# A change to a kernel

A Trainium2 kernel in raw Bass. Each change is traced through the code before it is run; then its result is given, and at the end why.

## The inputs

From the reference program:

~~~python
D_MODEL = 1024
BATCH = 1
SEQ = 512
DEPTH = 2
D_MIX = D_MODEL
D_LRU = D_MIX // 2
H_LRU = 8
LRU_BLK = D_LRU // H_LRU
CONV_W = 4
LRU_C = 8.0
D_NSA = D_MIX - D_LRU
HEAD_DIM = 64
N_HEADS = D_NSA // HEAD_DIM
N_KV = 2
GROUP = N_HEADS // N_KV
KV_W = N_KV * HEAD_DIM
CMP_LEN = 32
CMP_STRIDE = 16
CMP_HID = 256
SLC_BLK = 64
SLC_TOPK = 16
WINDOW = 512
WIN_QBLK = 128
SLC_QBLK = 64
ROPE_THETA = 10000.0
EPS = 1e-6
NEG = -1e30
FORCE_BONUS = 1e4
SCALE = HEAD_DIM ** -0.5
D_IN = 2 * D_LRU + 2 * D_NSA + 6 * KV_W + 3 * N_HEADS
kernel_name = 'hymba_griffin_nsa_hybrid'
F32 = jnp.float32
_drawn_inputs = setup_inputs
def setup_inputs(seed: int = 0) -> dict:
    key = jax.random.key(seed)
    ks = jax.random.split(key, 20)
    nrm = lambda k, shape, scale: jax.random.normal(k, shape, dtype=F32) * scale
    u = jax.random.uniform(ks[7], (DEPTH, D_LRU), dtype=F32, minval=0.9, maxval=0.999)
    a0 = u ** (1.0 / LRU_C)
    return {
        'x': nrm(ks[0], (BATCH, SEQ, D_MODEL), 1.0),
        'norm_g': 1.0 + nrm(ks[1], (DEPTH, D_MODEL), 0.02),
        'w_in': nrm(ks[2], (DEPTH, D_MODEL, D_IN), D_MODEL ** -0.5),
        'conv_w': nrm(ks[3], (DEPTH, CONV_W, D_LRU), CONV_W ** -0.5),
        'conv_b': nrm(ks[4], (DEPTH, D_LRU), 0.02),
        'lru_wa': nrm(ks[5], (DEPTH, H_LRU, LRU_BLK, LRU_BLK), LRU_BLK ** -0.5),
        'lru_ba': nrm(ks[6], (DEPTH, D_LRU), 0.02),
        'lru_wi': nrm(ks[8], (DEPTH, H_LRU, LRU_BLK, LRU_BLK), LRU_BLK ** -0.5),
        'lru_bi': nrm(ks[9], (DEPTH, D_LRU), 0.02),
        'lru_lambda': jnp.log(a0) - jnp.log1p(-a0),
        'cmp_pos_k': nrm(ks[10], (DEPTH, CMP_LEN, HEAD_DIM), 0.1),
        'cmp_pos_v': nrm(ks[11], (DEPTH, CMP_LEN, HEAD_DIM), 0.1),
        'cmp_k_w1': nrm(ks[12], (DEPTH, CMP_LEN * HEAD_DIM, CMP_HID), (CMP_LEN * HEAD_DIM) ** -0.5),
        'cmp_k_w2': nrm(ks[13], (DEPTH, CMP_HID, HEAD_DIM), CMP_HID ** -0.5),
        'cmp_v_w1': nrm(ks[14], (DEPTH, CMP_LEN * HEAD_DIM, CMP_HID), (CMP_LEN * HEAD_DIM) ** -0.5),
        'cmp_v_w2': nrm(ks[15], (DEPTH, CMP_HID, HEAD_DIM), CMP_HID ** -0.5),
        'w_out': nrm(ks[16], (DEPTH, D_MIX, D_MODEL), D_MIX ** -0.5),
        'final_g': 1.0 + nrm(ks[17], (D_MODEL,), 0.02),
    }
def setup_inputs(seed=0):
    import zlib
    import numpy as np
    out = dict(_drawn_inputs(seed))
    spreads = {}
    factors = {'norm_g': 4.944,
     'lru_ba': 8.0,
     'lru_bi': 8.0,
     'cmp_pos_k': 8.0,
     'cmp_pos_v': 3.366,
     'final_g': 2.875}
    for name, (base, spread) in spreads.items():
        noise = np.random.default_rng([zlib.crc32(name.encode()), seed]).standard_normal(out[name].shape)
        drawn = base * np.exp(spread * noise) if base else spread * noise
        out[name] = __import__('jax').numpy.asarray(drawn.astype(out[name].dtype))
    for name, factor in factors.items():
        out[name] = (out[name] * factor).astype(out[name].dtype)
    return out
~~~

## The kernel

This version passes the check below. Parts that the changes do not touch are left out, as marked.

~~~python
from contextlib import ExitStack
import numpy as np
import concourse.bass as bass
from concourse import mybir
F32, F32R, BF16 = mybir.dt.float32, mybir.dt.float32r, mybir.dt.bfloat16
ALU, ACT, AX = mybir.AluOpType, mybir.ActivationFunctionType, mybir.AxisListType
P = 128
D_MODEL, SEQ, DEPTH = 1024, 512, 2
D_LRU = D_NSA = 512
LRU_BLK, CONV_W = 64, 4
HD, N_KV, GROUP = 64, 2, 4
CMP_LEN, CMP_STRIDE, CMP_HID = 32, 16, 256
EPS, BIG = 1e-6, 1e30
KT = D_MODEL // P
TT = SEQ // P
CT = D_LRU // P
NC = SEQ // CMP_STRIDE - CMP_LEN // CMP_STRIDE + 1
NPAIR = CMP_LEN // 2
NCOL = N_KV * NC + 1
HT = CMP_HID // P
COL_U, COL_GL, COL_Q, COL_GN = 0, 512, 1024, 1536
COL_KC, COL_VC, COL_KS, COL_VS, COL_KW, COL_VW, COL_GATE = 2048, 2176, 2304, 2432, 2560, 2688, 2816
N_GATE = 24
PG, PFG, PCW, PCB, PBA, PBI, PLAM, NPAR = 0, 16, 24, 56, 64, 72, 80, 88
N_STAGE, N_RING, N_PT, N_E = 3, 2, 4, 3
FILL = {0: ("gn1",), 1: ("gn2",), 2: ("gn3",)}
def schedule():
    s = []
    for l in range(DEPTH):
        def z(*names):
            s.extend(("Z", l, name) for name in names)
        def c1(kv, *parts):
            s.extend(("C1", l, kv, part) for part in parts)
        z("gl0", "gl1", "kc")
        s.append(("FLAT", l, 0))
        z("vc")
        c1(0, 0, 1)
        z("u0")
        c1(0, 2, 3)
        s.append(("SILU", l, 0))
        z("u1")
        s.extend([("HID", l, 0), ("FLAT", l, 1), ("GATES", l, 0)])
        z("gl2")
        c1(1, 0, 1)
        s.append(("GATES", l, 1))
        z("gl3")
        c1(1, 2, 3)
        s.append(("SILU", l, 1))
        z("ks")
        s.extend([("HID", l, 1), ("LRU", l, 0)])
        z("u2")
        s.append(("ROPE", l, "ks"))
        z("kw")
        s.extend([("LOW", l, "ks"), ("GATES", l, 2)])
        z("u3")
        s.append(("ROPE", l, "kw"))
        z("q0")
        s.extend([("LOW", l, "kw"), ("GATES", l, 3)])
        z("vs")
        s.append(("LRU", l, 1))
        s.append(("ROPE", l, "q0"))
        z("q1")
        s.extend([("LOW", l, "q0"), ("TURN", l, "vs")])
        z("vw")
        s.append(("ROPE", l, "q1"))
        z("q2")
        s.extend([("LOW", l, "q1"), ("TURN", l, "vw")])
        z("gate")
        s.append(("ROPE", l, "q2"))
        z("q3")
        s.extend([("LOW", l, "q2"), ("TURN", l, "gate")])
        z("gn0")
        s.extend([("ROPE", l, "q3"), ("LOW", l, "q3")])
        n = 0
        for i in reversed(range(TT)):
            for b in range(2):
                for pair in range(2):
                    s.append(("UNIT", l, (i, b, pair), FILL.get(n, ())))
                    n += 1
                    if n == 3:
                        s.append(("CSOFT", l))
        s.append(("UNIT", l, None, ()))
        s += [("OUT", l, m) for m in range(KT)]
        s.append(("NORM", l))
    s.append(("FINAL",))
    return s
def stem(name):
    return name.rstrip("0123")
class Plan:
    def __init__(self, sched):
        self.split = []
        self.z = [(("X", m), "dve") for m in range(KT)]
        self.aux = [("params", "dve"), ("pos", "dve"), (("ss", -1), "dve"), (("rb", -1), "act")]
        self.e = []
        last = None
        for st in sched:
            k = st[0]
            if k in ("Z", "OUT"):
                self.chunk(st)
                if k == "Z" and stem(st[2]) != "u":
                    self.e.append(st[1:])
            elif k == "GATES":
                self.z += [((*st, "a"), "act"), ((*st, "i"), "act")]
            elif k == "C1" and st[3] == 3:
                self.aux.append((("C1", st[1], st[2]), "dve"))
            elif k == "HID":
                self.aux.append((st, "dve"))
            elif k == "TURN":
                self.aux.append((st, "act"))
            elif k == "ROPE" and stem(st[2]) == "q":
                self.aux.append((st, "dve"))
            elif k == "UNIT":
                for name in st[3]:
                    self.chunk(("Z", st[1], name))
                    self.e.append((st[1], name))
                if last and last[1:] == (1, 1):
                    self.e.append((st[1], f"y{last[0]}"))
                last = st[2]
            elif k == "NORM":
                self.aux += [(("ss", st[1]), "dve"), (("rb", st[1]), "act")]
            elif k == "FINAL":
                self.z += [(("F", m), "tok") for m in range(KT)]
        self.loads, n = self.split[:N_RING], N_RING
        for st in sched:
            if st[0] == "C1":
                self.loads.append(st)
            steps = self.steps_ahead(st)
            self.loads += self.split[n:n + steps]
            n += steps
        self.split_no = {key: n for n, key in enumerate(self.split)}
        self.load_no = {key: n for n, key in enumerate(self.loads)}
        self.z_no = {key: n for n, (key, _) in enumerate(self.z)}
        self.aux_no = {key: n for n, (key, _) in enumerate(self.aux)}
        self.e_no = {key: n for n, key in enumerate(self.e)}
        self.rope = [st[1:] for st in sched if st[0] == "ROPE"]
        self.rope_no = {key: n for n, key in enumerate(self.rope)}
        self.units = [(st[1], *st[2]) for st in sched if st[0] == "UNIT" and st[2]]
        self.unit_no = {key: n for n, key in enumerate(self.units)}
        self.turns, self.first_turn = 0, {}
        for key in self.units:
            self.first_turn[key] = self.turns
            self.turns += self.turns_of(key)
        self.silus, self.ropes, n_silu, n_rope = {}, {}, 0, 0
        for st in sched:
            names = st[2:] if st[0] == "Z" else st[3] if st[0] == "UNIT" else ()
            for name in names:
                if stem(name) in ("gl", "gn"):
                    self.silus[(st[1], name)], self.ropes[(st[1], name)] = n_silu, n_rope
                    n_silu += 1
            if st[0] == "ROPE":
                self.silus[st], self.ropes[st] = n_silu, n_rope
                n_rope += 1
        self.staged_at, count = {}, [0] * N_STAGE
        for n, key in enumerate(self.loads):
            count[n % N_STAGE] += 16 * self.pieces(key)
            self.staged_at[key] = count[n % N_STAGE]
    def chunk(self, st):
        self.split.append(st)
        self.z.append((st, "out" if st[0] == "OUT" else "dve"))
    @staticmethod
    def steps_ahead(st):
        return 1 if st[0] in ("Z", "OUT") else len(st[3]) if st[0] == "UNIT" else 0
    @staticmethod
    def turns_of(key):
        _, i, b, _ = key
        return i + 1 + (b == 1)
    @staticmethod
    def unit_order(turns):
        order = [("S", 0), ("S", 1), ("S", 2)]
        for k in range(turns + 1):
            if k < turns:
                order.append(("T", k))
            if k == 0:
                order.append(("S", 3))
            if 1 <= k <= turns:
                order.append(("W", k - 1))
        return order
    @staticmethod
    def pieces(key):
        if key[0] == "OUT":
            return 3
        return 2 if key[0] == "Z" and stem(key[2]) in ("q", "gn", "gate") else 1
    def freed(self, uses, n):
        who = uses[n][1]
        return who, sum(w == who for _, w in uses[:n + 1])
def hybrid_trunk(nc, x, norm_g, w_in, conv_w, conv_b, lru_wa, lru_ba, lru_wi, lru_bi, lru_lambda,
                 cmp_pos_k, cmp_pos_v, cmp_k_w1, cmp_k_w2, cmp_v_w1, cmp_v_w2, w_out, final_g,
                 rope_cos, rope_sin, out):
    sched = schedule()
    plan = Plan(sched)
    split_no, load_no, z_no, aux_no, e_no = plan.split_no, plan.load_no, plan.z_no, plan.aux_no, plan.e_no
    rope_no, unit_no, first_turn = plan.rope_no, plan.unit_no, plan.first_turn
    ctx = ExitStack()
    with ctx:
        def sb(name, shape, dt=F32):
            return ctx.enter_context(nc.sbuf_tensor(name, shape, dt))
        def sem(name):
            return ctx.enter_context(nc.semaphore(name))
        def psum(name, n):
            return [ctx.enter_context(nc.psum_tensor(f"{name}{k}", [P, SEQ], F32)) for k in range(n)]
        xT = sb("xT", [P, KT, SEQ])
        h_hi, h_lo = sb("h_hi", [P, KT, SEQ], F32R), sb("h_lo", [P, KT, SEQ], F32R)
        y_hi, y_lo = sb("y_hi", [P, KT, SEQ], F32R), sb("y_lo", [P, KT, SEQ], F32R)
        stage = sb("stage", [P, N_STAGE, KT * P])
        w_hi, w_lo = sb("w_hi", [P, N_RING, KT * P], F32R), sb("w_lo", [P, N_RING, KT * P], F32R)
        probs = sb("probs", [P, 8, SEQ])
        probsT = sb("probsT", [P, N_PT, SEQ])
        q_st = sb("q_st", [P, 8, SEQ], F32R)
        k_st = sb("k_st", [P, 2, N_KV, 2, SEQ], F32R)
        v_sb = sb("v_sb", [P, 2, TT, P])
        silu_g = sb("silu_g", [P, 4, SEQ])
        cosT, sinT = sb("cosT", [P, SEQ]), sb("sinT", [P, SEQ])
        ident, ones = sb("ident", [P, P]), sb("ones", [P, P])
        ident_b, causal_b = sb("ident_b", [P, P], BF16), sb("causal_b", [P, P], BF16)
        E = sb("E", [P, N_E, SEQ])
        swp = sb("swp", [P, SEQ])
        rstd = sb("rstd", [P, SEQ])
        upad = sb("upad", [P, SEQ + CONV_W - 1])
        cmpb = sb("cmpb", [P, NPAIR * NCOL])
        bd = sb("bd", [P, CT, 2, P])
        w2 = sb("w2", [P, 2, HT, HD])
        par, posT = sb("par", [P, NPAR]), sb("posT", [P, 2, DEPTH, NPAIR])
        hb, hid = sb("hb", [P, HT, NCOL]), sb("hid", [P, HT, NCOL - 1])
        kc_bd, vc_sb = sb("kc_bd", [P, N_KV * NC]), sb("vc_sb", [NC, N_KV, HD])
        mask_c, row_ok = sb("mask_c", [P, TT, NC]), sb("row_ok", [P, TT])
        gates = sb("gates", [P, TT, N_GATE])
        mn, rs, coef = sb("mn", [P, 2, 4]), sb("rs", [P, 2, 4]), sb("coef", [P, 2, 4])
        mnc, rsc = sb("mnc", [P, TT, 8]), sb("rsc", [P, TT, 8])
        soft = sb("soft", [P, 5, 8])
        nsp, psp = sb("nsp", [P, 8]), sb("psp", [P, 8])
        hba, hbi = sb("hba", [P, 8]), sb("hbi", [P, 8])
        ms, mhalf, rt = sb("ms", [P, TT]), sb("mhalf", [P, TT]), sb("rt", [P, TT])
        par_row, pos_row = E[:, 0, 0:P], E[:, 0, P:2 * P]
        flat = cmpb[:, :].rearrange("p (j c) -> p j c", c=NCOL)
        sc = cmpb[:, 0:TT * 8 * NC].rearrange("p (i h c) -> p i h c", i=TT, c=NC)
        x_tok = probs[:, :, :].rearrange("p (t a) n -> p t (a n)", t=TT)
        sq_tmp, sq_acc = swp, upad[:, CONV_W - 1:]
        diag = probs[:, 0, :]
        UC, A = [probs[:, 0, :], probs[:, 1, :]], [probs[:, 2, :], probs[:, 3, :]]
        M, IU = [probs[:, 4, :], probs[:, 5, :]], [probs[:, 6, :], probs[:, 7, :]]
        THR, THI, TH, SQ = (probsT[:, n, :] for n in range(4))
        z_ps, s_ps, t_ps = psum("z_ps", 2), psum("s_ps", 2), psum("t_ps", 2)
        (o_ps,), (a_ps,) = psum("o_ps", 1), psum("a_ps", 1)
        s_ps.append(a_ps)
        x_in, par_in, tab_in, small_in = sem("x_in"), sem("par_in"), sem("tab_in"), sem("small_in")
        staged = [sem(f"staged{k}") for k in range(N_STAGE)]
        stored = sem("stored")
        hi_split, lo_pool, lo_dve, cmp_used = sem("hi_split"), sem("lo_pool"), sem("lo_dve"), sem("cmp_used")
        z_full, z_dve, z_act = sem("z_full"), sem("z_dve"), sem("z_act")
        a_full, a_dve, a_act = sem("a_full"), sem("a_dve"), sem("a_act")
        s_full, t_full = sem("s_full"), sem("t_full")
        dve_link, pool_link = sem("dve_link"), sem("pool_link")
        first_consts = sem("first_consts")
        consts, lam_ok, exp_lam, lru_par = sem("consts"), sem("lam_ok"), sem("exp_lam"), sem("lru_par")
        x_new, h_hi_ok, h_lo_ok = sem("x_new"), sem("h_hi_ok"), sem("h_lo_ok")
        squared, sq_added, root_ok, diag_ok = sem("squared"), sem("sq_added"), sem("root_ok"), sem("diag_ok")
        gate_tanh, silu_ok = sem("gate_tanh"), sem("silu_ok")
        conv_ok, a_ok, th_ok, sq_ok, m_ok, root_m = sem("conv_ok"), sem("a_ok"), sem("th_ok"), sem("sq_ok"), sem("m_ok"), sem("root_m")
        ylru_ok, ylru_hi, ylru_lo = sem("ylru_ok"), sem("ylru_hi"), sem("ylru_lo")
        flat_ok, hid_in, hid_tanh, hid_ok = sem("flat_ok"), sem("hid_in"), sem("hid_tanh"), sem("hid_ok")
        rot_ok, rope_hi, rope_lo = sem("rot_ok"), sem("rope_hi"), sem("rope_lo")
        cs_sub, cs_exp, cs_ok = sem("cs_sub"), sem("cs_exp"), sem("cs_ok")
        min_ok, exp_ok, p_ok, pt_act, pt_dve, pv_done = sem("min_ok"), sem("exp_ok"), sem("p_ok"), sem("pt_act"), sem("pt_dve"), sem("pv_done")
        ynsa_ok, ynsa_hi, ynsa_lo = sem("ynsa_ok"), sem("ynsa_hi"), sem("ynsa_lo")
        fin_ok, tok_ok = sem("fin_ok"), sem("tok_ok")
        z_free, a_free = {"dve": z_dve, "act": z_act, "out": x_new, "tok": tok_ok}, {"dve": a_dve, "act": a_act}
        N_CONST = 8
        def wait_z(eng, key):
            n = z_no[key]
            if n >= 2:
                who, count = plan.freed(plan.z, n - 2)
                eng.wait_ge(z_free[who], count)
        def wait_aux(eng, key):
            n = aux_no[key]
            if n >= 1:
                who, count = plan.freed(plan.aux, n - 1)
                eng.wait_ge(a_free[who], count)
        def z_bank(key):
            return z_ps[z_no[key] % 2]
        def e_slot(key):
            return E[:, e_no[key] % N_E, :]
        def stage_of(key):
            return stage[:, load_no[key] % N_STAGE, :]
        def units_before(l):
            return 4 * TT * l
        def turns_before(l):
            return plan.turns // DEPTH * l
        def wait_low(eng, n):
            is_out = plan.split[n][0] == "OUT"
            count = sum((key[0] == "OUT") == is_out for key in plan.split[:n + 1])
            eng.wait_ge(lo_dve if is_out else lo_pool, count)
        def head(unit, j):
            return GROUP * (j // 2) + 2 * unit[3] + j % 2
        def wait_turned(eng, n):
            eng.wait_ge(pt_dve if n % 2 else pt_act, n // 2 + 1)
        def chunk_done(n):
            return z_no[plan.split[n]] + 1
        block = ctx.enter_context(nc.Block())
        @block.sync
        def _(sync):
# ... lines 301 to 314 left out
            def load(n):
                key = plan.loads[n]
                if n >= N_STAGE:
                    old = plan.loads[n - N_STAGE]
                    if old[0] == "C1":
                        if old[3] == 3:
                            sync.wait_ge(a_full, aux_no[old[:3]] + 1)
                        else:
                            sync.wait_ge(cmp_used, 3 * (2 * old[1] + old[2]) + old[3] + 1)
# ... lines 324 to 345 left out
                if stem(name) in ("q", "gn"):
                    at = (COL_Q if stem(name) == "q" else COL_GN) + int(name[-1]) * HD
                    for g in range(N_KV):
                        src = w[:, :, at + g * GROUP * HD:at + g * GROUP * HD + HD]
                        sync.dma_start(dst[:, :, g * HD:(g + 1) * HD], src).then_inc(done, 16)
                elif name == "gate":
                    sync.dma_start(dst[:, :, 0:N_GATE], w[:, :, COL_GATE:COL_GATE + N_GATE]).then_inc(done, 16)
                    sync.dma_start(dst[:, :, N_GATE:P], w[:, :, COL_GATE - P + N_GATE:COL_GATE]).then_inc(done, 16)
# ... lines 354 to 358 left out
            def small_weights(l):
                if l == 0:
                    sync.wait_ge(consts, N_CONST)
                else:
                    sync.wait_ge(z_full, z_no[("GATES", l - 1, CT - 1, "i")] + 1)
                    sync.wait_ge(a_dve, plan.freed(plan.aux, aux_no[("HID", l - 1, 1)])[1])
                for ab, w in enumerate((lru_wa, lru_wi)):
                    for h in range(2):
                        sync.dma_start(bd[h * HD:(h + 1) * HD, :, ab, h * HD:(h + 1) * HD],
                                       w[l].rearrange("(t h) i j -> h i t j", h=2)[h]).then_inc(small_in, 16)
                for kv, w in enumerate((cmp_k_w2, cmp_v_w2)):
                    sync.dma_start(w2[:, kv, :, :], w[l].rearrange("(m p) d -> p m d", p=P)).then_inc(small_in, 16)
# ... lines 371 to 390 left out
        def _(pool):
            links = [0]
            def link(ins):
                links[0] += 1
                ins.then_inc(pool_link, 1)
                pool.wait_ge(pool_link, links[0])
# ... lines 397 to 416 left out
            def split_lo(n):
                pool.wait_ge(hi_split, n + 1)
                if n >= N_RING:
                    pool.wait_ge(z_full, chunk_done(n - N_RING))
                pool.tensor_tensor(w_lo[:, n % N_RING, :], stage_of(plan.split[n]),
                                   w_hi[:, n % N_RING, :].bitcast(F32), ALU.subtract).then_inc(lo_pool, 1)
            def add_square(tag, m):
                n = (tag + 1) * KT + m
                pool.wait_ge(squared, n + 1)
                if m == 0:
                    pool.tensor_copy(sq_acc, sq_tmp[:, :]).then_inc(sq_added, 1)
                else:
                    pool.wait_ge(sq_added, n)
                    pool.tensor_tensor(sq_acc, sq_acc, sq_tmp[:, :], ALU.add).then_inc(sq_added, 1)
            def root(tag):
                pool.wait_ge(a_dve, plan.freed(plan.aux, aux_no[("ss", tag)])[1])
                pool.tensor_tensor(rt[:, :], ms[:, :], mhalf[:, :], ALU.pow).then_inc(root_ok, 1)
            split_lo(0)
# ... lines 435 to 465 left out
        def _(act):
            def split_hi(n):
                key = plan.split[n]
                act.wait_ge(staged[load_no[key] % N_STAGE], plan.staged_at[key])
                if n >= N_RING:
                    act.wait_ge(z_full, chunk_done(n - N_RING))
                act.activation(w_hi[:, n % N_RING, :], stage_of(key), ACT.Copy).then_inc(hi_split, 1)
            def norm_tile(tag, m):
                n = (tag + 1) * KT + m
                if tag + 1 < DEPTH:
                    col = PG + n
                    act.activation(h_hi[:, m, :], xT[:, m, :], ACT.Copy, scale=par[:, col:col + 1]).then_inc(h_hi_ok, 1)
                if n >= 1:
                    act.wait_ge(sq_added, n)
                act.activation(sq_tmp[:, :], xT[:, m, :], ACT.Square).then_inc(squared, 1)
            def rstd_in(tag):
                act.wait_ge(a_full, aux_no[("rb", tag)] + 1)
                act.activation(rstd[:, :], a_ps[:, :], ACT.Copy).then_inc(a_act, 1)
            def silu_tanh(l, name, n):
                act.wait_ge(z_dve, plan.freed(plan.z, z_no[("Z", l, name)])[1])
                if name == "gl0":
                    act.wait_ge(sq_added, KT * (l + 1))
                if n >= 1:
                    act.wait_ge(silu_ok, n)
                if plan.ropes[(l, name)]:
                    act.wait_ge(rot_ok, plan.ropes[(l, name)])
                act.activation(swp[:, :], e_slot((l, name)), ACT.Tanh, scale=0.5).then_inc(gate_tanh, 1)
# ... lines 493 to 496 left out
            split = N_RING
            act.wait_ge(a_dve, 2)
            act.wait_ge(lam_ok, 1)
            act.activation(soft[:, 2, :], soft[:, 1, :], ACT.Exp, scale=-1.0).then_inc(exp_lam, 1)
# ... lines 501 to 504 left out
            for st in sched:
# ... lines 506 to 513 left out
                elif kind == "GATES":
# ... lines 515 to 523 left out
                    act.activation(THI, z_bank((*st, "i"))[:, :], ACT.Tanh, bias=hbi[:, n:n + 1], scale=0.5).then_inc(z_act, 1)
                    act.wait_ge(z_act, plan.freed(plan.z, z_no[(*st, "i")])[1])
                    act.activation(A[t % 2], THR, ACT.Exp, bias=nsp[:, n:n + 1], scale=nsp[:, n:n + 1]).then_inc(a_ok, 1)
                    act.activation(TH, THR, ACT.Tanh, bias=psp[:, n:n + 1], scale=psp[:, n:n + 1]).then_inc(th_ok, 1)
# ... lines 528 to 537 left out
                elif kind == "SILU":
                    c = 2 * st[1] + st[2]
                    act.wait_ge(hid_in, c + 1)
                    act.activation(hid[:, :, :], hb[:, :, 0:NCOL - 1], ACT.Tanh, scale=0.5).then_inc(hid_tanh, 1)
                elif kind == "ROPE":
                    n = rope_no[st[1:]]
                    act.wait_ge(rot_ok, n + 1)
# ... lines 545 to 556 left out
                    ins.then_inc(rope_hi, 1)
                elif kind == "TURN":
                    _, l, name = st
                    act.wait_ge(a_full, aux_no[st] + 1)
                    if l >= 1:
                        act.wait_ge(pv_done, turns_before(l))
                    if name == "gate":
                        act.activation(gates[:, :, :], a_ps[:, 0:TT * N_GATE].rearrange("p (t n) -> p t n", t=TT),
                                       ACT.Tanh, scale=0.5).then_inc(a_act, 1)
                    else:
                        act.activation(v_sb[:, 0 if name == "vs" else 1, :, :],
                                       a_ps[:, :].rearrange("p (t n) -> p t n", t=TT), ACT.Copy).then_inc(a_act, 1)
                elif kind == "CSOFT":
                    act.wait_ge(cs_sub, st[1] + 1)
# ... lines 571 to 616 left out
        def _(dve):
            links = [0]
            def link(ins):
                links[0] += 1
                ins.then_inc(dve_link, 1)
                dve.wait_ge(dve_link, links[0])
            def h_low(tag, m):
                n = (tag + 1) * KT + m
                dve.wait_ge(h_hi_ok, n + 1)
                dve.scalar_tensor_tensor(out=h_lo[:, m, :], in0=xT[:, m, :], scalar=par[:, PG + n:PG + n + 1],
                                         in1=h_hi[:, m, :].bitcast(F32), op0=ALU.mult, op1=ALU.subtract).then_inc(h_lo_ok, 1)
            def split_lo(n):
                if plan.split[n][0] == "OUT":
                    dve.wait_ge(hi_split, n + 1)
                    dve.tensor_tensor(w_lo[:, n % N_RING, :], stage_of(plan.split[n]),
                                      w_hi[:, n % N_RING, :].bitcast(F32), ALU.subtract).then_inc(lo_dve, 1)
            def mean_square(tag):
                dve.wait_ge(a_full, aux_no[("ss", tag)] + 1)
                dve.tensor_scalar(ms[:, :], a_ps[:, 0:TT], 1.0 / D_MODEL, EPS, ALU.mult, ALU.add).then_inc(a_dve, 1)
            def diagonal(tag):
                dve.wait_ge(root_ok, tag + 2)
                for t in range(TT):
                    ins = dve.tensor_scalar(diag[:, t * P:(t + 1) * P], ident[:, :], rt[:, t:t + 1], None, ALU.mult)
                ins.then_inc(diag_ok, 1)
            def wait_e(key):
# ... lines 642 to 647 left out
                elif name in ("kc", "vc"):
                    dve.wait_ge(flat_ok, 2 * l + (name == "vc") + 1)
                elif name in ("vs", "vw", "gate"):
                    dve.wait_ge(a_full, aux_no[("TURN", l, name)] + 1)
                elif stem(name) in ("gl", "gn"):
                    dve.wait_ge(silu_ok, plan.silus[(l, name)] + 1)
                elif stem(name) == "y":
                    dve.wait_ge(ynsa_lo, TT * l + TT - int(name[-1]))
            def silu(l, name, n):
                dve.wait_ge(gate_tanh, n + 1)
                dve.scalar_tensor_tensor(out=silu_g[:, int(name[-1]), :], in0=swp[:, :], scalar=1.0,
                                         in1=e_slot((l, name)), op0=ALU.add, op1=ALU.mult).then_inc(silu_ok, 1)
            def projected(st):
# ... lines 661 to 670 left out
                if name == "gl0":
                    dve.wait_ge(a_act, plan.freed(plan.aux, aux_no[("rb", l - 1)])[1])
                if stem(name) == "q":
                    dve.scalar_tensor_tensor(out=dst, in0=z_bank(st)[:, :], scalar=-(HD ** -0.5), in1=rstd[:, :],
                                             op0=ALU.mult, op1=ALU.mult).then_inc(z_dve, 1)
                else:
                    dve.tensor_tensor(dst, z_bank(st)[:, :], rstd[:, :], ALU.mult).then_inc(z_dve, 1)
                dve.wait_ge(z_dve, plan.freed(plan.z, z_no[st])[1])
            dve.wait_ge(a_full, aux_no["params"] + 1)
            dve.tensor_copy(par[:, :], a_ps[:, 0:NPAR]).then_inc(a_dve, 1)
            dve.wait_ge(a_full, aux_no["pos"] + 1)
            dve.tensor_copy(posT[:, :, :, :], a_ps[:, 0:2 * DEPTH * NPAIR]
                            .rearrange("p (v l j) -> p v l j", v=2, l=DEPTH)).then_inc(a_dve, 1)
            dve.wait_ge(a_dve, 2)
            dve.tensor_scalar(hba[:, :], par[:, PBA:PBA + 8], 0.5, None, ALU.mult)
            dve.tensor_scalar(hbi[:, :], par[:, PBI:PBI + 8], 0.5, None, ALU.mult)
# ... lines 687 to 714 left out
            for st in sched:
# ... lines 716 to 728 left out
                        def tap(j):
                            c = PCW + (CONV_W * l + j) * CT + t
                            return upad[:, j:j + SEQ], par[:, c:c + 1]
# ... lines 732 to 757 left out
                elif kind == "FLAT":
# ... lines 759 to 761 left out
                    if c >= 1:
                        dve.wait_ge(a_full, aux_no[("C1", (c - 1) // 2, (c - 1) % 2)] + 1)
                    if kv == 0 and l >= 1:
                        dve.wait_ge(t_full, turns_before(l))
# ... lines 766 to 772 left out
                elif kind == "SILU":
                    _, l, kv = st
                    c = 2 * l + kv
                    dve.wait_ge(a_full, aux_no[("C1", l, kv)] + 1)
                    dve.tensor_copy(hb[:, :, :], a_ps[:, 0:HT * (NCOL + 1)].rearrange("p (m c) -> p m c", m=HT)[:, :, 0:NCOL]).then_inc(a_dve, 1)
                    dve.wait_ge(a_dve, plan.freed(plan.aux, aux_no[("C1", l, kv)])[1])
                    for m in range(HT):
                        ins = dve.tensor_scalar(hb[:, m, 0:NCOL - 1], hb[:, m, 0:NCOL - 1], hb[:, m, NCOL - 1:NCOL], None, ALU.add)
# ... lines 781 to 784 left out
                elif kind == "HID":
                    _, l, kv = st
                    dve.wait_ge(a_full, aux_no[st] + 1)
                    if kv == 0:
                        dve.tensor_scalar(kc_bd[0:HD, 0:NC], a_ps[0:HD, 0:NC], 0.5, None, ALU.mult)
                        dve.tensor_scalar(kc_bd[HD:P, NC:2 * NC], a_ps[HD:P, NC:2 * NC], 0.5, None, ALU.mult).then_inc(a_dve, 1)
                    else:
                        dve.tensor_scalar(vc_sb[:, :, :], a_ps[0:NC, 0:P].rearrange("p (g d) -> p g d", g=N_KV), 0.5, None,
                                          ALU.mult).then_inc(a_dve, 1)
                elif kind == "ROPE":
                    _, l, name = st
                    n, e = rope_no[(l, name)], e_slot((l, name))
                    if stem(name) == "q":
                        r = int(name[-1])
                        dve.wait_ge(a_full, aux_no[st] + 1)
                        dve.tensor_tensor(sc[:, :, 2 * r:2 * r + 2, :],
                                          a_ps[:, 0:TT * N_KV * NC].rearrange("p (i g c) -> p i g c", i=TT, g=N_KV),
                                          mask_c[:, :, :].rearrange("p i (a c) -> p i a c", a=1).to_broadcast([P, TT, N_KV, NC]),
                                          ALU.add).then_inc(a_dve, 1)
                    if n >= 1:
                        dve.wait_ge(rot_ok, n)
# ... lines 806 to 812 left out
                    dve.tensor_tensor(e, e, swp[:, :], ALU.add).then_inc(rot_ok, 1)
                elif kind == "LOW":
                    _, l, name = st
                    n, e = rope_no[(l, name)], e_slot((l, name))
# ... lines 817 to 827 left out
                    ins.then_inc(rope_lo, 1)
                elif kind == "TURN" and st[2] == "gate":
                    dve.wait_ge(a_act, plan.freed(plan.aux, aux_no[st])[1])
                    link(dve.tensor_scalar(gates[:, :, :], gates[:, :, :], 1.0, 0.5, ALU.add, ALU.mult))
                elif kind == "CSOFT":
                    l = st[1]
                    dve.wait_ge(a_dve, plan.freed(plan.aux, aux_no[("ROPE", l, "q3")])[1])
                    link(dve.tensor_reduce(mnc[:, :, :], sc[:, :, :, :], AX.X, ALU.min))
                    sc3 = sc[:, :, :, :].rearrange("p i h c -> p (i h) c")
                    def spread(v):
                        return v[:, :, :].rearrange("p i (h a) -> p (i h) a", a=1).to_broadcast([P, TT * 8, NC])
# ... lines 839 to 848 left out
                elif kind == "UNIT":
# ... lines 850 to 865 left out
                    if unit:
# ... lines 867 to 871 left out
                        link(dve.reciprocal(c, rs[:, u % 2, :]))
                        gate = gates[:, i, :].rearrange("p (g r b) -> p b g r", g=N_KV, b=3)[:, 1 + b, :, 2 * pair:2 * pair + 2]
                        c4 = c.rearrange("p (g r) -> p g r", g=N_KV)
                        link(dve.tensor_tensor(c4, c4, gate, ALU.mult))
                        for j in range(4):
                            ph = probs[:, 4 * (u % 2) + j, 0:W]
# ... lines 878 to 881 left out
                        projected(("Z", l, name))
                        silu(l, name, plan.silus[(l, name)])
                    if last and last[2:] == (1, 1):
                        i = last[1]
                        n = TT * l + TT - 1 - i
                        key = (l, f"y{i}")
                        e = e_slot(key).rearrange("p (r q) -> p r q", r=GROUP)
                        dve.wait_ge(pv_done, first_turn[last] + plan.turns_of(last))
                        wait_e(key)
                        dve.scalar_tensor_tensor(out=e, in0=o_ps[:, :].rearrange("p (r q) -> p r q", r=GROUP), scalar=0.5,
                                                 in1=silu_g[:, :, i * P:(i + 1) * P], op0=ALU.mult, op1=ALU.mult).then_inc(ynsa_ok, 1)
                        dve.wait_ge(ynsa_hi, n + 1)
                        dve.tensor_tensor(y_lo[:, CT:KT, i * P:(i + 1) * P], e,
                                          y_hi[:, CT:KT, i * P:(i + 1) * P].bitcast(F32), ALU.subtract).then_inc(ynsa_lo, 1)
                    last = (l, *unit) if unit else None
                elif kind == "OUT":
                    _, l, m = st
                    dve.wait_ge(z_full, z_no[st] + 1)
                    dve.tensor_tensor(xT[:, m, :], xT[:, m, :], z_bank(st)[:, :], ALU.add).then_inc(x_new, 1)
                    if l + 1 < DEPTH:
                        h_low(l, m)
                elif kind == "NORM":
                    mean_square(st[1])
                    diagonal(st[1])
                elif kind == "FINAL":
                    dve.wait_ge(a_act, plan.freed(plan.aux, aux_no[("rb", DEPTH - 1)])[1])
                    for m in range(KT):
                        dve.scalar_tensor_tensor(out=xT[:, m, :], in0=xT[:, m, :], scalar=par[:, PFG + m:PFG + m + 1],
                                                 in1=rstd[:, :], op0=ALU.mult, op1=ALU.mult).then_inc(fin_ok, 1)
        @block.tensor
        def _(pe):
            def z_product(key, first, last):
                n = split_no[key]
                slot, bank = n % N_RING, z_bank(key)
                l, is_out = key[1], key[0] == "OUT"
                x_hi, x_lo = (y_hi, y_lo) if is_out else (h_hi, h_lo)
                if first == 0:
                    pe.wait_ge(hi_split, n + 1)
                    wait_low(pe, n)
                    wait_z(pe, key)
                for at in range(first, last):
                    k, part = divmod(at, 3)
                    if part == 0 and not is_out and key[2] == "gl0":
                        pe.wait_ge(h_lo_ok, KT * l + k + 1)
                    w = (w_hi, w_hi, w_lo)[part]
                    act_in = (x_hi, x_lo, x_hi)[part]
                    ins = pe.matmul(bank[:, :], w[:, slot, k * P:(k + 1) * P], act_in[:, k, :],
                                    start=(at == 0), stop=(at == 3 * KT - 1))
                if last == 3 * KT:
                    ins.then_inc(z_full, 1)
            def sum_squares(tag):
                wait_aux(pe, ("ss", tag))
                pe.wait_ge(sq_added, KT * (tag + 2))
                for t in range(TT):
                    ins = pe.matmul(a_ps[:, t:t + 1], sq_acc[:, t * P:(t + 1) * P], ones[:, 0:1], start=True, stop=True)
                ins.then_inc(a_full, 1)
            def spread_rstd(tag):
                wait_aux(pe, ("rb", tag))
                pe.wait_ge(diag_ok, tag + 2)
                pe.matmul(a_ps[:, :], ones[:, :], diag, start=True, stop=True).then_inc(a_full, 1)
            def scores(u, j):
                l, i, b, _ = plan.units[u]
                h = head(plan.units[u], j)
                n, W, g = 4 * u + j, P * (i + 1), h // GROUP
                if n >= 3:
                    pe.wait_ge(exp_ok, n - 2)
                q = q_st[:, h, i * P:(i + 1) * P]
                bank = s_ps[n % 3]
                pe.matmul(bank[:, 0:W], q, k_st[:, b, g, 0, 0:W], start=True, stop=False)
                pe.matmul(bank[:, W - P:W], ident_b[:, :], causal_b[:, :], start=False, stop=False)
                pe.matmul(bank[:, 0:W], q, k_st[:, b, g, 1, 0:W], start=False, stop=True).then_inc(s_full, 1)
            def turn(key, k):
                l, i, b, pair = key
                u, n = unit_no[key], first_turn[key] + k
                bank = t_ps[n % 2]
                if n >= 2:
                    wait_turned(pe, n - 2)
                if k == 0:
                    pe.wait_ge(p_ok, 4 * (u + 1))
                if k > i:
                    pe.wait_ge(cs_ok, l + 1)
                for j in range(4):
                    if k <= i:
                        ins = pe.transpose(bank[:, j * P:(j + 1) * P], probs[:, 4 * (u % 2) + j, k * P:(k + 1) * P], ident[:, :])
                    else:
                        g, r = divmod(head(key, j), GROUP)
                        ins = pe.transpose(bank[0:NC, j * P:(j + 1) * P], sc[:, i, 2 * r + g, :], ident[:, :])
                ins.then_inc(t_full, 1)
            def weigh(key, k):
                l, i, b, pair = key
                n = first_turn[key] + k
                wait_turned(pe, n)
                first = b == 0 and k == 0 and pair == 0
                done = TT * l + TT - 1 - i
                if first and done >= 1:
                    pe.wait_ge(ynsa_ok, done)
                for g in range(N_KV):
                    if k <= i:
                        v, rows = v_sb[:, b, k, g * HD:(g + 1) * HD], P
                    else:
                        v, rows = vc_sb[:, g, :], NC
                    ins = pe.matmul(o_ps[g * HD:(g + 1) * HD, pair * 2 * P:(pair + 1) * 2 * P], v,
                                    probsT[0:rows, n % N_PT, g * 2 * P:(g + 1) * 2 * P],
                                    start=first, stop=(k > i), skip_group_check=True)
                ins.then_inc(pv_done, 1)
            pe.wait_ge(first_consts, 1)
            pe.wait_ge(par_in, 16 * 9)
            pe.transpose(a_ps[:, 0:NPAR], par_row[0:NPAR, :], ident[0:NPAR, 0:NPAR]).then_inc(a_full, 1)
            wait_aux(pe, "pos")
            n_pos = 2 * DEPTH * NPAIR
            pe.transpose(a_ps[:, 0:n_pos], pos_row[0:n_pos, :], ident[0:n_pos, 0:n_pos]).then_inc(a_full, 1)
            pe.wait_ge(x_in, 16 * TT)
            for m in range(KT):
                wait_z(pe, ("X", m))
                for t in range(TT):
                    ins = pe.transpose(z_bank(("X", m))[:, t * P:(t + 1) * P], x_tok[:, t, m * P:(m + 1) * P], ident[:, :])
                ins.then_inc(z_full, 1)
            last = None
            for st in sched:
                kind = st[0]
                if kind in ("Z", "OUT"):
                    if kind == "OUT" and st[2] == 0:
                        pe.wait_ge(ylru_lo, CT * (st[1] + 1))
                        pe.wait_ge(ynsa_lo, TT * (st[1] + 1))
                    z_product(st, 0, 3 * KT)
                    if kind == "Z" and st[2] == "gl0":
                        sum_squares(st[1] - 1)
                    if kind == "Z" and st[2] == "gl1":
                        spread_rstd(st[1] - 1)
                elif kind == "NORM" and st[1] == DEPTH - 1:
                    sum_squares(st[1])
                    spread_rstd(st[1])
                elif kind == "GATES":
                    _, l, t = st
                    pe.wait_ge(conv_ok, CT * l + t + 1)
                    if t == 0:
                        pe.wait_ge(small_in, 96 * (l + 1))
                    for ab, which in enumerate("ai"):
                        wait_z(pe, (*st, which))
                        pe.matmul(z_bank((*st, which))[:, :], bd[:, t, ab, :], UC[t % 2], start=True, stop=True).then_inc(z_full, 1)
                elif kind == "C1":
                    _, l, kv, part = st
                    if part == 0:
                        wait_aux(pe, ("C1", l, kv))
                        pe.wait_ge(flat_ok, 2 * l + kv + 1)
                    pe.wait_ge(staged[load_no[st] % N_STAGE], plan.staged_at[st])
                    w1 = stage_of(st).rearrange("p (j n) -> p j n", j=4)
                    for j in range(4):
                        for m in range(HT):
                            ins = pe.matmul(a_ps[:, m * (NCOL + 1):m * (NCOL + 1) + NCOL], w1[:, j, m * P:(m + 1) * P],
                                            flat[:, 4 * part + j, :], start=(part == j == m == 0),
                                            stop=(part == 3 and j == 3), skip_group_check=True)
                    ins.then_inc(a_full if part == 3 else cmp_used, 1)
                elif kind == "HID":
                    _, l, kv = st
                    wait_aux(pe, st)
                    pe.wait_ge(small_in, 96 * (l + 1))
                    pe.wait_ge(hid_ok, 2 * l + kv + 1)
                    for g in range(N_KV):
                        for m in range(HT):
                            h = hid[:, m, g * NC:(g + 1) * NC]
                            if kv == 0:
                                o, a, b = a_ps[g * HD:(g + 1) * HD, g * NC:(g + 1) * NC], w2[:, kv, m, :], h
                            else:
                                o, a, b = a_ps[0:NC, g * HD:(g + 1) * HD], h, w2[:, kv, m, :]
                            ins = pe.matmul(o, a, b, start=(m == 0), stop=(m == HT - 1), skip_group_check=True)
                    ins.then_inc(a_full, 1)
                elif kind == "TURN":
                    _, l, name = st
                    who, count = plan.freed(plan.z, z_no[("Z", l, name)])
                    pe.wait_ge(z_free[who], count)
                    wait_aux(pe, st)
                    e = e_slot((l, name))
                    rows = N_GATE if name == "gate" else P
                    for t in range(TT):
                        ins = pe.transpose(a_ps[:, t * rows:(t + 1) * rows], e[0:rows, t * P:(t + 1) * P], ident[0:rows, 0:rows])
                    ins.then_inc(a_full, 1)
                elif kind == "ROPE" and stem(st[2]) == "q":
                    _, l, name = st
                    who, count = plan.freed(plan.z, z_no[("Z", l, name)])
                    pe.wait_ge(z_free[who], count)
                    wait_aux(pe, st)
                    for i in range(TT):
                        ins = pe.matmul(a_ps[:, i * N_KV * NC:(i + 1) * N_KV * NC], e_slot((l, name))[:, i * P:(i + 1) * P],
                                        kc_bd[:, :], start=True, stop=True)
                    ins.then_inc(a_full, 1)
                elif kind == "UNIT":
                    _, l, unit, fill = st
                    if unit and unit_no[(l, *unit)] == units_before(l):
                        pe.wait_ge(consts, N_CONST)
                        pe.wait_ge(a_dve, plan.freed(plan.aux, aux_no[("ROPE", l, "q3")])[1])
                        pe.wait_ge(rope_hi, 6 * (l + 1))
                        pe.wait_ge(rope_lo, 6 * (l + 1))
                    for what, k in plan.unit_order(plan.turns_of(last) if last else 0):
                        if what == "S" and unit:
                            scores(unit_no[(l, *unit)], k)
                            if k >= 1:
                                for name in fill:
                                    z_product(("Z", l, name), (k - 1) * KT, k * KT)
                        elif what == "T" and last:
                            turn(last, k)
                        elif what == "W" and last:
                            weigh(last, k)
                    last = (l, *unit) if unit else None
                elif kind == "FINAL":
                    for m in range(KT):
                        wait_z(pe, ("F", m))
                        pe.wait_ge(fin_ok, m + 1)
                        for t in range(TT):
                            ins = pe.transpose(z_bank(("F", m))[:, t * P:(t + 1) * P], xT[:, m, t * P:(t + 1) * P], ident[:, :])
                        ins.then_inc(z_full, 1)
_INS = ["x", "norm_g", "w_in", "conv_w", "conv_b", "lru_wa", "lru_ba", "lru_wi", "lru_bi", "lru_lambda",
        "cmp_pos_k", "cmp_pos_v", "cmp_k_w1", "cmp_k_w2", "cmp_v_w1", "cmp_v_w2", "w_out", "final_g"]
def rope_tables():
    inv = np.float32(1.0) / np.float32(10000.0) ** (np.arange(0, HD, 2, dtype=np.float32) / np.float32(HD))
    ang = (np.arange(SEQ, dtype=np.float32)[:, None] * inv[None, :].astype(np.float32)).astype(np.float32)
    c, s = np.cos(ang).T.astype(np.float32), np.sin(ang).T.astype(np.float32)
    return np.ascontiguousarray(np.concatenate([c] * 4)), np.ascontiguousarray(np.concatenate([s, -s] * 2))
def kernel(**inputs):
    import concourse.bacc as bacc
    from concourse.bass_utils import run_bass_kernel_spmd
    nc = bacc.Bacc("TRN2", target_bir_lowering=False, num_devices=1)
    arrays, args = {}, []
    named = [(name, np.ascontiguousarray(inputs[name])) for name in _INS]
    for name, a in [*named, *zip(("rope_cos", "rope_sin"), rope_tables())]:
        arrays[f"in_{name}"] = a
        args.append(nc.dram_tensor(f"in_{name}", a.shape, mybir.dt.from_np(a.dtype), kind="ExternalInput").ap())
    args.append(nc.dram_tensor("out", (1, SEQ, D_MODEL), F32, kind="ExternalOutput").ap())
    hybrid_trunk(nc, *args)
    return run_bass_kernel_spmd(nc, [arrays], core_ids=[0]).results[0]["out"]
~~~

## The check

Each version is built for the chip and then run in the instruction-level simulator with its race detector on. The run must end, and the outputs must be finite and agree with the reference within bounds. A version can fail by a data race, a semaphore race, a deadlock, NaN or inf, wrong values, a read of memory that it has not written, or a refusal by the build. The simulator fills memory that was never written with NaN and refuses most reads of bytes that still belong to an earlier tile.

## Change 1, to the kernel above

~~~diff
--- before.py
+++ after.py
@@ -65,12 +65,12 @@
         s.append(("ROPE", l, "q1"))
         z("q2")
         s.extend([("LOW", l, "q1"), ("TURN", l, "vw")])
+        z("q3")
+        s.append(("ROPE", l, "q2"))
         z("gate")
-        s.append(("ROPE", l, "q2"))
-        z("q3")
-        s.extend([("LOW", l, "q2"), ("TURN", l, "gate")])
+        s.extend([("LOW", l, "q2"), ("ROPE", l, "q3")])
         z("gn0")
-        s.extend([("ROPE", l, "q3"), ("LOW", l, "q3")])
+        s.extend([("LOW", l, "q3"), ("TURN", l, "gate")])
         n = 0
         for i in reversed(range(TT)):
             for b in range(2):
@@ -1069,7 +1069,7 @@
                     _, l, unit, fill = st
                     if unit and unit_no[(l, *unit)] == units_before(l):
                         pe.wait_ge(consts, N_CONST)
-                        pe.wait_ge(a_dve, plan.freed(plan.aux, aux_no[("ROPE", l, "q3")])[1])
+                        pe.wait_ge(a_act, plan.freed(plan.aux, aux_no[("TURN", l, "gate")])[1])
                         pe.wait_ge(rope_hi, 6 * (l + 1))
                         pe.wait_ge(rope_lo, 6 * (l + 1))
                     for what, k in plan.unit_order(plan.turns_of(last) if last else 0):
~~~

### Trace

1. The diff, in order.
 - Hunk 1 reorders one layer's schedule tail. Old: `gate`, ROPE q2, `q3`, LOW q2, TURN gate, `gn0`, ROPE q3, LOW q3. New: `q3`, ROPE q2, `gate`, LOW q2, ROPE q3, `gn0`, LOW q3, TURN gate. It touches E slots, z_ps banks, a_ps turns, `swp`, weight slots and the counts derived in `Plan` from their order.
 - Hunk 2: the PE wait before a layer's first scores becomes `a_act` at TURN gate instead of `a_dve` at ROPE q3. It touches a_ps, which is also `s_ps[2]`.

2. Does each moved step still follow its producer? Z q3 precedes ROPE q3 and LOW q3; Z gate precedes TURN gate; Z q2 precedes ROPE q2. Each engine iterates over the one `sched`, and the numbers `z_no`, `aux_no`, `e_no`, `rope_no` come from it. Rope order remains ks, kw, q0, q1, q2, q3, so `rope_hi`/`rope_lo` at 6 per layer still mean all six.

3. E ring, three slots. The `self.e` tail was q1, vw, q2, gate, q3, gn0, gn1, gn2; it is now q1, vw, q2, q3, gate, gn0, gn1, gn2. Per layer the indices are q1=10, vw=11, q2=12, q3=13, gate=14, gn0=15 (slots 1,2,0,1,2,0 in layer 0).
 - q3 replaces q1: LOW q1 is on DVE before Z q3.
 - gate replaces vw: `dve.wait_ge(a_full, aux_no[("TURN", l, name)] + 1)`, and PE issues TURN vw before Z q3.
 - gn0 replaces q2: LOW q2 precedes it.
 - gn1 (first UNIT's fill) replaces q3: LOW q3 precedes it.
 - gn2 replaces gate: the printed TURN wait, with PE's TURN gate before any UNIT.
 The branch of `wait_e` for q names is left out; LOW is nevertheless ahead of every such overwrite in the schedule, so no circular demand arises.

4. a_ps order: TURN vw (act), ROPE q2 (dve), ROPE q3 (dve), TURN gate (act). PE calls `wait_aux` for each: ROPE q2 waits for ACT's vw copy, ROPE q3 for DVE's q2 addition into `sc`, TURN gate for DVE's q3 addition. Is the new UNIT wait sufficient before score j=2 overwrites a_ps? TURN gate is now the last aux use; `plan.freed` yields ACT's count through its tanh read of a_ps. PE has already waited for q3's `a_dve` ahead of TURN gate. Keeping the old wait alone would have missed the gate read; the edit covers both readers. At layer end `wait_aux(("ss", l))` automatically names TURN gate, already met.

5. `swp` sharing. `ropes[(l,"gn0")]` rises from 5 to 6 in layer 0 and from 11 to 12 in layer 1. ACT's tanh for gn0 waits `rot_ok` for q3, whose last addition precedes Z gn0 on DVE. `silus[ROPE q3]` falls from 5 to 4, since gn0 now follows. Part of DVE ROPE's swp code is left out; ROPE q3 now directly follows ROPE q2 as a swp user, and the printed `if n >= 1: dve.wait_ge(rot_ok, n)` covers that.

6. Can engines block each other? PE runs z q3, ROPE q2, z gate, ROPE q3, z gn0, TURN gate.
 - ROPE q2 on PE needs `z_dve` for q2 and ACT's vw copy, both earlier in their queues.
 - z gate needs q2's bank freed; its high split waits `z_full` of q2.
 - ROPE q3 on PE needs DVE to finish q2's sc addition, which comes before projected gate.
 - DVE LOW q2 needs ACT's q2 high part, which needs only `rot_ok` for q2.
 - DVE at gn0 waits `gate_tanh`; ACT reaches it after ROPE q3 and needs `rot_ok` 6, already produced.
 - LOW q3 needs `rope_hi` 6, before gn0 on ACT.
 - ACT TURN gate needs PE's transpose; DVE's TURN gate then needs `a_act`. No edge points backward.

7. z banks and weights: positions swap but remain consecutive. gate waits on q2's DVE release, gn0 on q3's. Both q and gate have two pieces, so `staged_at` grows by 32 either way, keyed by name. `load` is partly left out; its printed part is keyed by plan.

8. `gates`: ACT writes, DVE rescales after `a_act` with `link`, and units read later on DVE. Is anything read earlier? The first reader is in a UNIT, after TURN gate. CSOFT still waits `a_dve` for ROPE q3, whose aux number is recomputed.

9. Weighing: the riskiest new access is the first unit's third score into a_ps after the gate tanh reads it; the new `a_act` wait orders it, with `wait_aux` covering q3. Nothing printed breaks; hidden name-specific lines are the residual risk. The forecast is a pass.

Verdict before the run: it passes the check (chance of passing: 92 in 100).

### Result

The version passed the check.

## Why change 1 passed

A near version failed with a data race:

~~~text
PsumBankConflict: PSUM bank conflict (core 0): PE WRITE(a_ps0) and the earlier Activation READ(a_ps0) both use PSUM bank 7, partitions 0-31, and nothing orders them: the earlier instruction is Activation instruction #92 and engine PE is only synchronized with Activation instructions through #91.
Prior Instruction I-834 : ACT Activation wait:S[a_full]>=15 out=[dt.float32@gates_set:[[96, 128], [1, 96]]] in=[dt.float32@a_ps0_set:[[512, 128], [1, 96]], 0, 0.5, 0] func=ActivationFunctionType.Tanh  update:S[a_act]++1
[cut]
~~~

From that version to this one:

~~~diff
--- before.py
+++ after.py
@@ -1070,5 +1070,5 @@
                     if unit and unit_no[(l, *unit)] == units_before(l):
                         pe.wait_ge(consts, N_CONST)
-                        pe.wait_ge(a_dve, plan.freed(plan.aux, aux_no[("ROPE", l, "q3")])[1])
+                        pe.wait_ge(a_act, plan.freed(plan.aux, aux_no[("TURN", l, "gate")])[1])
                         pe.wait_ge(rope_hi, 6 * (l + 1))
                         pe.wait_ge(rope_lo, 6 * (l + 1))
~~~

The easiest place to break was PSUM bank `a_ps`, which `s_ps.append(a_ps)` also makes `s_ps[2]`. After the reorder, TURN gate rather than ROPE q3 is the layer's last `aux` use before the units. TURN gate's reader is ACT (`self.aux.append((st, "act"))`), so a DVE count no longer shows that the bank is free. The passing version waits `pe.wait_ge(a_act, plan.freed(plan.aux, aux_no[("TURN", l, "gate")])[1])`. DVE's read for ROPE q3 is covered because PE already ran `wait_aux(pe, st)` for TURN gate.

The near version differs only in keeping the wait on `a_dve` for ROPE q3. That wait adds nothing there, since TURN gate's `wait_aux` met it. Its message names the unordered pair's reader: the ACT Tanh into `gates` with `a_full>=15`, which is layer 0's TURN gate (aux number 14, so 15). PE was synchronized with ACT only through #91 and the Tanh is #92. The PE write is likely the unit's third score (`n=2`, bank `s_ps[2]`), which has no `exp_ok` wait because `n >= 3` is false; the printed part does not name it.

The rule comes from the message and from the Trainium skill's PSUM page: two engines on one bank and quadrant must be ordered, because the hardware raises an error when they access it at the same time. The chip result is not run.

The trace in hindsight. The forecast was right. Step 4 decided it: TURN gate is now the last `a_ps` reader, the `a_act` wait covers it, and `wait_aux` covers q3's addition.

Some numbers are false for layer 1. Step 4 asks about "score j=2" (step 9 "third score") without limit. With `n = 4u + j`, layer 0 starts at `n=0`, so `j=2` is right. Layer 1 starts at `u=16`, `n=64`, and 65 % 3 = 2, so `j=1` reaches `a_ps` first. The wait precedes every score, so the verdict stands.

Step 5's `silus[ROPE q3]` from 5 to 4 and step 6's `rot_ok` 6 and `rope_hi` 6 are also layer 0's numbers; in layer 1 they are 13 to 12, 12 and 12. The other E-slot, silu, rope and weight-ring counts recount correctly. Steps 3, 5, 6 and 7 leaned partly on left-out lines (`wait_e`, DVE's ROPE, ACT's ROPE, where step 6 says "needs only", and `load`); the pass settles those for the simulator.

To carry over. When steps that share a PSUM bank are reordered, find which engine now reads the bank last and check that the next writer is ordered behind that read, as here by a wait on that engine's count, and not only behind the read that was last before.
